# A change to a kernel

A Trainium2 kernel in Tile. Each change is traced through the code before it is run; then its result is given, and at the end why.

## The reference

~~~python
import math
import jax, jax.numpy as jnp
from jax import lax
import numpy as np
D_MODEL = 1024
BATCH = 1
SEQ = 512
DEPTH = 1
HEAD_DIM = 64
SB_HEADS = 8
DIL_PAIRS = ((128, 1), (512, 4), (2048, 16))
DIL_HEADS_PER_GROUP = 4
DIL_HEADS = DIL_HEADS_PER_GROUP * len(DIL_PAIRS)
SB_WIDTH = SB_HEADS * HEAD_DIM
DIL_WIDTH = DIL_HEADS * HEAD_DIM
DIL_OUT_WIDTH = DIL_HEADS_PER_GROUP * HEAD_DIM
IN_WIDTH = 3 * SB_WIDTH + 3 * DIL_WIDTH + 2 * D_MODEL
D_FF = ((8 * D_MODEL + 3 * 256 - 1) // (3 * 256)) * 256
Q_BLOCK = 128
RMS_EPS = 1e-6
ALIBI_MAX_BIAS = 8.0
SPLITS = tuple(int(c) for c in np.cumsum([SB_WIDTH, SB_WIDTH, SB_WIDTH, DIL_WIDTH, DIL_WIDTH, DIL_WIDTH, D_MODEL]))
kernel_name = "hybrid_stickbreak_dilated_gated"
def rms_norm(x, g):
    xf = x.astype(jnp.float32)
    y = xf * lax.rsqrt(jnp.mean(xf * xf, axis=-1, keepdims=True) + RMS_EPS) * g.astype(jnp.float32)
    return y.astype(x.dtype)
def alibi_slopes(n):
    return jnp.exp2(-ALIBI_MAX_BIAS * jnp.arange(1, n + 1, dtype=jnp.float32) / n)
def stick_breaking_attention(q, k, v):
    b, s, h, dh = q.shape
    nb = s // Q_BLOCK
    scale = 1.0 / math.sqrt(dh)
    qb = q.reshape(b, nb, Q_BLOCK, h, dh).transpose(1, 0, 3, 2, 4)
    kpos = jnp.arange(s)
    def block(args):
        q_blk, t0 = args
        z = jnp.einsum('bhqd,bkhd->bhqk', q_blk, k, preferred_element_type=jnp.float32) * scale
        tpos = t0 + jnp.arange(Q_BLOCK)
        causal = kpos[None, :] < tpos[:, None]
        log_keep = jnp.where(causal, jax.nn.log_sigmoid(-z), 0.0)
        log_after = lax.cumsum(log_keep, axis=3, reverse=True) - log_keep
        a = jnp.where(causal, jnp.exp(jax.nn.log_sigmoid(z) + log_after), 0.0)
        return jnp.einsum('bhqk,bkhd->bqhd', a.astype(v.dtype), v)
    out = lax.map(block, (qb, jnp.arange(nb) * Q_BLOCK))
    return out.transpose(1, 0, 2, 3, 4).reshape(b, s, h * dh)
def dilated_group_attention(q, k, v, window, dilation, slopes):
    b, s, h, dh = q.shape
    L = s // dilation
    w = window // dilation
    blk = w
    nb = -(-L // blk)
    lp = nb * blk
    def to_sub(t):
        t = t.reshape(b, L, dilation, h, dh).transpose(0, 2, 3, 1, 4)
        return jnp.pad(t, ((0, 0), (0, 0), (0, 0), (0, lp - L), (0, 0)))
    def band(t):
        t = jnp.pad(t, ((0, 0), (0, 0), (0, 0), (blk, 0), (0, 0))).reshape(b, dilation, h, nb + 1, blk, dh)
        return jnp.concatenate([t[:, :, :, :-1], t[:, :, :, 1:]], axis=4)
    qb = to_sub(q).reshape(b, dilation, h, nb, blk, dh)
    kb = band(to_sub(k))
    vb = band(to_sub(v))
    scores = jnp.einsum('brhnqd,brhnkd->brhnqk', qb, kb, preferred_element_type=jnp.float32) / math.sqrt(dh)
    qa = jnp.arange(blk)
    kc = jnp.arange(2 * blk)
    dist = blk + qa[:, None] - kc[None, :]
    key_idx = (jnp.arange(nb)[:, None] - 1) * blk + kc[None, :]
    valid = ((dist >= 0) & (dist <= w))[None, :, :] & (key_idx >= 0)[:, None, :]
    scores = scores - slopes[:, None, None, None] * (dist * dilation).astype(jnp.float32)
    scores = jnp.where(valid, scores, -jnp.inf)
    m = scores.max(-1)
    p = jnp.exp(scores - m[..., None])
    l = p.sum(-1)
    num = jnp.einsum('brhnqk,brhnkd->brhnqd', p, vb.astype(jnp.float32))
    def from_sub(t):
        t = t.reshape((b, dilation, h, lp) + t.shape[5:])[:, :, :, :L]
        t = jnp.moveaxis(t, 3, 1)
        return t.reshape((b, s, h) + t.shape[4:])
    return from_sub(num), from_sub(m), from_sub(l)
def dilated_mixture_attention(q, k, v):
    b, s, _, dh = q.shape
    slopes = alibi_slopes(DIL_HEADS)
    nums, ms, ls = [], [], []
    for g, (window, dilation) in enumerate(DIL_PAIRS):
        sl = slice(g * DIL_HEADS_PER_GROUP, (g + 1) * DIL_HEADS_PER_GROUP)
        n_g, m_g, l_g = dilated_group_attention(q[:, :, sl], k[:, :, sl], v[:, :, sl], window, dilation, slopes[sl])
        nums.append(n_g); ms.append(m_g); ls.append(l_g)
    m = jnp.stack(ms)
    wts = jnp.exp(m - m.max(0))
    den = (wts * jnp.stack(ls)).sum(0)
    num = (wts[..., None] * jnp.stack(nums)).sum(0)
    out = num / den[..., None]
    return out.reshape(b, s, DIL_OUT_WIDTH)
def setup_inputs(seed: int = 0) -> dict:
    key = jax.random.key(seed)
    ks = jax.random.split(key, 11)
    f32 = jnp.float32
    def nrm(k, shape, fan_in):
        return jax.random.normal(k, shape, f32) * (fan_in ** -0.5)
    return {
        "x": jax.random.normal(ks[0], (BATCH, SEQ, D_MODEL), f32),
        "norm_mix_g": 1.0 + 0.01 * jax.random.normal(ks[1], (DEPTH, D_MODEL), f32),
        "w_in": nrm(ks[2], (DEPTH, D_MODEL, IN_WIDTH), D_MODEL),
        "w_sb_up": nrm(ks[3], (DEPTH, SB_WIDTH, D_MODEL), SB_WIDTH),
        "w_dil_up": nrm(ks[4], (DEPTH, DIL_OUT_WIDTH, D_MODEL), DIL_OUT_WIDTH),
        "w_out": nrm(ks[5], (DEPTH, D_MODEL, D_MODEL), D_MODEL),
        "norm_ffn_g": 1.0 + 0.01 * jax.random.normal(ks[6], (DEPTH, D_MODEL), f32),
        "w_ffn_in": nrm(ks[7], (DEPTH, D_MODEL, 2 * D_FF), D_MODEL),
        "w_ffn_out": nrm(ks[8], (DEPTH, D_FF, D_MODEL), D_FF),
        "norm_final_g": 1.0 + 0.01 * jax.random.normal(ks[9], (D_MODEL,), f32),
    }
def reference(x, norm_mix_g, w_in, w_sb_up, w_dil_up, w_out, norm_ffn_g, w_ffn_in, w_ffn_out, norm_final_g):
    b, s, _ = x.shape
    for i in range(DEPTH):
        u = rms_norm(x, norm_mix_g[i])
        proj = u @ w_in[i]
        q_sb, k_sb, v_sb, q_dl, k_dl, v_dl, gate_sb, gate_dl = jnp.split(proj, SPLITS, axis=-1)
        heads_sb = lambda t: t.reshape(b, s, SB_HEADS, HEAD_DIM)
        heads_dl = lambda t: t.reshape(b, s, DIL_HEADS, HEAD_DIM)
        o_sb = stick_breaking_attention(heads_sb(q_sb), heads_sb(k_sb), heads_sb(v_sb))
        o_dl = dilated_mixture_attention(heads_dl(q_dl), heads_dl(k_dl), heads_dl(v_dl)).astype(x.dtype)
        y_sb = o_sb @ w_sb_up[i]
        y_dl = o_dl @ w_dil_up[i]
        merged = jax.nn.sigmoid(gate_sb) * y_sb + jax.nn.sigmoid(gate_dl) * y_dl
        x = x + merged @ w_out[i]
        u2 = rms_norm(x, norm_ffn_g[i])
        g_ff, up_ff = jnp.split(u2 @ w_ffn_in[i], 2, axis=-1)
        x = x + (jax.nn.silu(g_ff) * up_ff) @ w_ffn_out[i]
    return rms_norm(x, norm_final_g)
_drawn_inputs = setup_inputs
def setup_inputs(seed=0):
    import zlib
    import numpy as np
    out = dict(_drawn_inputs(seed))
    spreads = {}
    factors = {'norm_mix_g': 8.0, 'norm_ffn_g': 7.821, 'norm_final_g': 5.701}
    for name, (base, spread) in spreads.items():
        noise = np.random.default_rng([zlib.crc32(name.encode()), seed]).standard_normal(out[name].shape)
        drawn = base * np.exp(spread * noise) if base else spread * noise
        out[name] = __import__('jax').numpy.asarray(drawn.astype(out[name].dtype))
    for name, factor in factors.items():
        out[name] = (out[name] * factor).astype(out[name].dtype)
    return out
~~~

## The kernel

This version passes the check below.

~~~python
import math
from contextlib import ExitStack, nullcontext
import concourse.bass as bass
import concourse.bass_isa as bass_isa
import concourse.tile as tile
from concourse import mybir
from concourse._compat import with_exitstack
from concourse.masks import make_identity
F32 = mybir.dt.float32
F32R = mybir.dt.float32r
BF16 = mybir.dt.bfloat16
AF = mybir.ActivationFunctionType
ALU = mybir.AluOpType
P = 128
S = 512
D = 1024
KD = D // P
DFF = 2816
KF = DFF // P
EPS = 1e-6
NEG = -(2.0 ** 100)
NOSYNC = mybir.DependencyInfo(mybir.DependencyClass.NoSync, mybir.DependencyReason.SCHED_ONLY)
BANKS = {"proj": 2, "att": 3}
RAW, NQ, N4, N2, NS = 3, 16, 9, 6, 4
HALVES = [0, 4, 1, 5, 2, 6, 3, 7]
PARTS = [range(0, 6), range(6, 12), range(12, 18), range(18, 22)]
FFN = []
for _i in range(KF):
    FFN.append(("in", _i))
    if _i >= 6:
        _p, _j = divmod(_i - 6, 6)
        _n = [1, 1, 1, 1, 2, 2][_j] if _p < 2 else 2
        _done = sum(1 for _s in FFN if _s[0] == "out" and _s[1] == _p)
        FFN += [("out", _p, _f) for _f in range(_done, _done + _n)]
FFN += [("out", 3, _f) for _f in range(KD)]
@with_exitstack
def trunk_kernel(ctx, tc, xT, gains, w_in, w_up, w_o, w_f, w_d, bias, out):
    nc = tc.nc
    V, A, G, T = nc.vector, nc.scalar, nc.gpsimd, nc.tensor
    cp = ctx.enter_context(tc.tile_pool(name="cp", bufs=1))
    wp = ctx.enter_context(tc.tile_pool(name="wp", bufs=3))
    xp = ctx.enter_context(tc.tile_pool(name="xp", bufs=1))
    pp = ctx.enter_context(tc.tile_pool(name="pp", bufs=2, space=bass.MemoryType.PSUM))
    ppa = tc.tile_pool(name="ppa", bufs=1, space=bass.MemoryType.PSUM)
    ppool = [ppa.__enter__(), None]
    def pair(name):
        return ppool[0].tile([P, 2, S], F32, tag="att", name=name, bufs=BANKS["att"])
    def bank(tag, name):
        if tag == "proj":
            return pp.tile([P, S], F32, tag=tag, name=name, bufs=BANKS[tag])
        if ppool[1] is not None:
            return ppool[1].tile([P, S], F32, tag="att" if tag == "alpha" else "sums", name=name, bufs=BANKS["att"])
        return pair(name)[:, 0, :]
    gt = cp.tile([P, 24], F32)
    nc.scalar.dma_start(out=gt, in_=gains)
    warm = cp.tile([P, P], BF16)
    V.memset(warm, 0.0)
    pw = bank("proj", "warm")
    for _ in range(9):
        T.matmul(pw, warm, warm.unsqueeze(1).to_broadcast([P, 4, P]), start=True, stop=True)
    A.preload_act_table_set("natural_log_exp_and_others")
    chunks = []
    def add_chunks(ap, n, per):
        for i in range(n):
            chunks.append(("plain", ap[i], per))
    add_chunks(w_in, 46, 1024)
    add_chunks(w_up, 8, 768)
    for f in HALVES:
        chunks.append(("plain", w_o[f], 1024))
    for step in FFN:
        if step[0] == "in":
            i = step[1]
            chunks += [("A1", w_f[2 * i], 1024), ("S23", w_f[2 * i + 1], 1024), ("S1", None, 1024), ("S4", None, 512)]
        else:
            _, p, f = step
            chunks.append(("plain", w_d[f][:, PARTS[p][0] * P:PARTS[p][-1] * P + P], len(PARTS[p]) * P))
    first_s4 = [c[0] for c in chunks].index("S4")
    raws, parts = {}, {}
    state = {"dma": 0, "split": 0}
    def dma_chunk(i):
        kind, ap, n = chunks[i]
        if kind == "S23":
            r = fpool[0].tile([P, 3, S], F32, tag="rawu", name=f"rawu{i}", bufs=2)
            nc.sync.dma_start(out=r[:, 1:3, :].rearrange("p a n -> p (a n)"), in_=ap)
        elif ap is not None:
            r = wp.tile([P, 1024], F32, tag="raw", name=f"raw{i}", bufs=RAW)
            nc.sync.dma_start(out=r[:, :n], in_=ap)
        else:
            return
        raws[i] = r
    def split_chunk(i):
        kind, _, n = chunks[i]
        if i < len(chunks) - 1 and i != first_s4:
            hi = wp.tile([P, 1024], F32R, tag="whi", name=f"whi{i}")
            lo = wp.tile([P, 1024], F32R, tag="wlo", name=f"wlo{i}")
        else:
            pair_ = wide(f"w{i}", F32R)
            hi, lo = pair_[:, 0, :], pair_[:, 1, :]
        parts[i] = (hi, lo)
        hi, lo = hi[:, :n], lo[:, :n]
        if kind == "plain":
            r = raws.pop(i)[:, :n]
        elif kind == "A1":
            r = raws[i]
        elif kind == "S23":
            u = raws[i]
            V.tensor_tensor(out=u[:, 0, :], in0=u[:, 1, :], in1=u[:, 2, :], op=ALU.add)
            r = raws["S23"] = wide(f"s23{i}")
            V.tensor_tensor(out=r, in0=u[:, 0:2, :], in1=raws[i - 1][:, :S].unsqueeze(1).to_broadcast([P, 2, S]), op=ALU.add)
        elif kind == "S1":
            r = raws.pop(i - 1)[:, 0:3:2, :]
        else:
            r = fpool[0].tile([P, S], F32, tag="s4", name=f"s4{i}", bufs=1)
            V.tensor_tensor(out=r, in0=raws["S23"][:, 0, :], in1=raws.pop(i - 3)[:, S:], op=ALU.add)
        if kind in ("S23", "S1"):
            hi, lo = (t.rearrange("p (a n) -> p a n", a=2) for t in (hi, lo))
        state["last"] = A.copy(hi, r)
        V.tensor_tensor(out=lo, in0=r, in1=hi.bitcast(F32), op=ALU.subtract)
    def weights(i, ahead=2):
        with tc.high_priority() if i > 4 else nullcontext():
            while state["split"] <= min(i + ahead, len(chunks) - 1):
                j = state["split"]
                while state["dma"] <= min(j + (2 if chunks[j][0] == "plain" else 4), len(chunks) - 1):
                    dma_chunk(state["dma"])
                    state["dma"] += 1
                split_chunk(j)
                state["split"] += 1
        return parts[i]
    def mm3(ps, shi, slo, mhi, mlo, first, last):
        T.matmul(ps, shi, mhi, start=first, stop=False)
        T.matmul(ps, shi, mlo, start=False, stop=False)
        T.matmul(ps, slo, mhi, start=False, stop=last)
    def split_to(hi, lo, src):
        A.copy(hi, src)
        return V.tensor_tensor(out=lo, in0=src, in1=hi.bitcast(F32), op=ALU.subtract)
    xh, xl = [], []
    sqp = ctx.enter_context(tc.tile_pool(name="sqp", bufs=2))
    fpool = [None]
    g32 = cp.tile([P, KD], F32)
    def norm_split(k, x, gcol, hi, lo):
        g = gt[:, gcol + k:gcol + k + 1]
        i = A.mul(hi, x, g)
        V.scalar_tensor_tensor(out=lo, in0=x, scalar=g, in1=hi.bitcast(F32), op0=ALU.mult, op1=ALU.subtract)
        return i
    def norm_square(k, x, acc, name):
        sq = acc if k == 0 else sqp.tile([P, S], F32, tag="sq", name=f"sq{name}_{k}")
        A.activation(sq, x, AF.Square)
        if k:
            V.tensor_tensor(out=acc, in0=acc, in1=sq, op=ALU.add)
    tp = ctx.enter_context(tc.tile_pool(name="tp", bufs=1))
    attp = tc.tile_pool(name="attp", bufs=1)
    ap_ = attp.__enter__()
    def wide(name, dt=F32):
        return tp.tile([P, 2, S], dt, tag="t4", name=name, bufs=N4)
    def small(name, dt=F32):
        return ap_.tile([P, S], dt, tag="t2", name=name, bufs=N2)
    acc1 = cp.tile([P, S], F32, tag="acc", name="acc1")
    for i in range(2):
        raws[i] = wp.tile([P, 1024], F32, tag="raw", name=f"raw{i}", bufs=RAW)
        parts[i] = tuple(wp.tile([P, 1024], F32R, tag=f"w{t}", name=f"w{t}{i}") for t in ("hi", "lo"))
    state.update(dma=2, split=2)
    xw = []
    for k in range(KD):
        if k % 2 == 0:
            cs = slice(k * P, (k + 2) * P)
            for i in range(2):
                nc.sync.dma_start(out=raws[i][:, cs], in_=w_in[i][:, cs])
                if i == 0:
                    xw.append(wide(f"x{k // 2}"))
                    nc.sync.dma_start(out=xw[-1][:, 0, :], in_=xT[k])
        else:
            nc.sync.dma_start(out=xw[-1][:, 1, :], in_=xT[k])
    for k in range(KD):
        cs = slice(k * P, (k + 2) * P)
        if k % 2 == 0:
            split_to(parts[0][0][:, cs], parts[0][1][:, cs], raws[0][:, cs])
        hi = xp.tile([P, S], F32R, tag=f"xh{k}", name=f"xh{k}")
        lo = xp.tile([P, S], F32R, tag=f"xl{k}", name=f"xl{k}")
        norm_split(k, xw[k // 2][:, k % 2, :], 0, hi, lo)
        if k % 2 == 0:
            split_to(parts[1][0][:, cs], parts[1][1][:, cs], raws[1][:, cs])
        xh.append(hi)
        xl.append(lo)
    with tc.high_priority():
        weights(0)
        for x in xw:
            i = A.activation(x, x, AF.Square)
            tc.add_manual_dep(i.ins, state["last"].ins.name, NOSYNC, reason="issue order")
        V.tensor_tensor(out=xw[0], in0=xw[0], in1=xw[1], op=ALU.add)
        V.tensor_tensor(out=xw[2], in0=xw[2], in1=xw[3], op=ALU.add)
        V.tensor_tensor(out=xw[0], in0=xw[0], in1=xw[2], op=ALU.add)
        V.tensor_tensor(out=acc1, in0=xw[0][:, 0, :], in1=xw[0][:, 1, :], op=ALU.add)
    ident = cp.tile([P, P], F32)
    make_identity(nc, ident)
    idb = cp.tile([P, P], BF16)
    V.tensor_copy(idb, ident)
    ones = cp.tile([P, P], F32)
    G.memset(ones, 1.0)
    mh = cp.tile([P, 8], F32)
    G.memset(mh, -0.5)
    tri0 = small("tri0")[:, :P]
    G.memset(tri0, -1.0)
    G.affine_select(out=tri0, in_=tri0, pattern=[[-1, P]], compare_op=ALU.is_ge, fill=0.0, base=0, channel_multiplier=1)
    tri = cp.tile([P, P], F32R)
    V.tensor_copy(tri, tri0)
    mask0 = small("mask0")[:, :2 * P].rearrange("p (a b) -> p a b", a=2)
    G.memset(mask0, NEG)
    G.affine_select(out=mask0, in_=mask0, pattern=[[0, 2], [-1, P]], compare_op=ALU.is_ge, fill=0.0, base=0, channel_multiplier=1)
    mask = cp.tile([P, 2, P], BF16)
    V.tensor_copy(mask, mask0)
    def blk(t, kind, c):
        if kind == 0:
            return t[:, c * P:(c + 1) * P]
        return t.rearrange("p (i c) -> p c i", c=4)[:, c, :]
    def row_factors(acc, n, name, ps=None):
        if ps is None:
            ps = bank("att", f"ss{name}")
        for j in range(n):
            T.matmul(ps[:, j:j + 1], blk(acc, j // 4, j % 4), ones[:, 0:1], start=j == 0, stop=True, skip_group_check=True)
        ms = cp.tile([P, 8], F32, tag="ms", name=f"ms{name}", bufs=2)
        V.tensor_scalar(out=ms[:, :n], in0=ps[:, :n], scalar1=1.0 / D, scalar2=EPS, op0=ALU.mult, op1=ALU.add)
        if name == "2":
            rows["ms2"] = ms
        r = cp.tile([P, 8], F32, tag="r", name=f"r{name}")
        G.tensor_tensor(out=r[:, :n], in0=ms[:, :n], in1=mh[:, :n], op=ALU.pow)
        return r
    def broadcast_rows(r, c0, n, name, ps=None):
        if ps is None:
            ps = bank("att", f"rb{name}")
        for c in range(n):
            T.matmul(ps[:, c * P:(c + 1) * P], r[:, c0 + c:c0 + c + 1].to_broadcast([P, P]), ident, start=c == 0, stop=True, skip_group_check=True)
        return ps
    ticks, steps = [0], []
    free = [0] * BANKS["att"]
    def can_take():
        return min(free) <= ticks[0]
    def take(name):
        assert can_take()
        free.remove(min(free))
        free.append(1 << 30)
        return pair(name)
    def give(after):
        free.remove(1 << 30)
        free.append(ticks[0] + after)
    def start(gen, after=0):
        steps.append([ticks[0] + after, gen])
    def tick(n=1):
        ticks[0] += n
        for s in list(steps):
            if (s[0]() if callable(s[0]) else ticks[0] >= s[0]):
                try:
                    w = next(s[1])
                    s[0] = w if callable(w) else ticks[0] + w
                except StopIteration:
                    steps.remove(s)
    rows = {}
    def row_steps():
        p = take("rows")
        with tc.high_priority():
            rows["r1"] = row_factors(acc1, 8, "1", p[:, 0, :])
        yield 7
        give(3)
        with tc.high_priority():
            rbp = broadcast_rows(rows["r1"], 0, 4, "1", p[:, 1, :])
            rows["rb"] = cp.tile([P, S], F32, tag="rb", name="rb1")
            V.tensor_copy(rows["rb"], rbp)
    ci = [0]
    def next_weights(ahead=2):
        w = weights(ci[0], ahead)
        ci[0] += 1
        return w
    def product(ps, mh_, ml_, w, nk, first=True, last=True, k0=0, between={}):
        hi, lo = w
        for k in range(nk):
            cs = slice(k * P, (k + 1) * P)
            mm3(ps, hi[:, cs], lo[:, cs], mh_[k0 + k], ml_[k0 + k], first and k == 0, last and k == nk - 1)
            tick()
            if k in between:
                with tc.high_priority():
                    between[k]()
    def proj_feature(name, scale=None, ps=None, blocks=False):
        if ps is None:
            ps = bank("proj", f"pj{name}")
            product(ps, xh, xl, next_weights(), KD)
        rb = rows["rb"]
        o = ap_.tile([P, S], F32, tag="qk", name=name, bufs=NQ)
        view = (lambda t, out=False: t.rearrange("p (c i) -> p i c" if out else "p (i c) -> p i c", c=4)) if blocks else (lambda t, out=False: t)
        with tc.high_priority():
            if scale is None:
                V.tensor_tensor(out=view(o, True), in0=view(ps), in1=view(rb), op=ALU.mult)
            else:
                V.scalar_tensor_tensor(out=view(o, True), in0=view(ps), scalar=scale, in1=view(rb), op0=ALU.mult, op1=ALU.mult)
        return o
    def proj_token(name, kind, wide_, pairs=0):
        v = ap_.tile([P, 4, wide_], F32, tag=name, name=name)
        nk = 1024 // wide_
        if wide_ == 512:
            banks = []
            for i in range(pairs):
                while not can_take():
                    tick()
                p = take(f"pv{name}{i}")
                banks += [p[:, 0, :], p[:, 1, :]]
            banks += [bank("proj", f"pv{name}{c}") for c in range(len(banks), 4)]
            order = [(j, c) for j in range(KD // nk) for c in range(4)]
            w = {}
        else:
            w = {0: next_weights(), 1: next_weights(1)}
            order = [(j, c) for c in range(4) for j in range(KD // nk)]
            banks = {}
        for j, c in order:
            if j not in w:
                w[j] = next_weights()
            if c not in banks if wide_ != 512 else False:
                banks[c] = bank("proj", f"pv{name}{c}")
            ps = banks[c][:, :wide_]
            whi, wlo = w[j]
            for i in range(nk):
                k = j * nk + i
                cs = slice(i * wide_, (i + 1) * wide_)
                mm3(ps, blk(xh[k], kind, c), blk(xl[k], kind, c), whi[:, cs], wlo[:, cs], k == 0, k == KD - 1)
                tick()
            if j == KD // nk - 1:
                with tc.high_priority():
                    A.mul(v[:, c, :], ps, rows["r1"][:, 4 * kind + c:4 * kind + c + 1])
        for i in range(pairs if wide_ == 512 else 0):
            give(4)
        return v
    o_hi, o_lo = {}, {}
    def split_out(i, name, src):
        if i < 4:
            hi = ap_.tile([P, S], F32R, tag=f"oh{name}", name=f"oh{name}")
            lo = ap_.tile([P, S], F32R, tag=f"ol{name}", name=f"ol{name}")
        else:
            hi, lo = (ap_.tile([P, S], F32R, tag="st", name=f"o{t}{name}", bufs=NS) for t in "hl")
        split_to(hi, lo, src)
        o_hi[i], o_lo[i] = hi, lo
    hs = [slice(0, 64), slice(64, 128)]
    def sb_pair(n, q, k, v, hb, done):
        def scores(name, parts):
            ps = take(f"z{n}{name}")
            for i, (a, o) in enumerate(parts):
                for h in range(2):
                    T.matmul(ps[:, h, o:o + S - a * P], k[hs[h], a * P:(a + 1) * P], q[hs[h], a * P:], start=i == 0, stop=False, skip_group_check=True)
            for h in range(2):
                diag = ps[:, h, :].rearrange("p (a b) -> p a b", b=P)
                diag = diag[:, 0:4:3, :] if len(parts) == 2 else diag[:, 0:1, :]
                T.matmul(diag, idb, mask[:, :len(parts)], start=False, stop=False, skip_group_check=True)
            return ps
        def breaks(name, ps, w):
            new = wide if w == S else lambda nm, dt=F32: small(nm, dt).rearrange("p (h q) -> p h q", h=2)
            ps = ps[:, :, :w]
            t, hi, lo = new(f"t{n}{name}"), new(f"h{n}{name}", F32R), new(f"l{n}{name}", F32R)
            A.activation(t, ps, AF.Abs)
            A.activation(t, t, AF.Exp, scale=-1.0)
            A.activation(t, t, AF.Ln, bias=1.0)
            V.scalar_tensor_tensor(out=t, in0=ps, scalar=0.0, in1=t, op0=ALU.max, op1=ALU.add)
            split_to(hi, lo, t)
            if name != "z":
                sums[name] = new(f"s{n}{name}")
                G.partition_all_reduce(sums[name].rearrange("p h q -> p (h q)"), t.rearrange("p h q -> p (h q)"), P, bass_isa.ReduceOp.add)
            return ps, hi, lo, lambda: new(f"e{n}{name}")
        def weigh(ps, hi, lo, new):
            for m in (hi, lo):
                for h in range(2):
                    T.matmul(ps[:, h, :], tri, m[:, h, :], start=False, stop=m is lo, skip_group_check=True)
            e = new()
            A.activation(e, ps, AF.Exp)
            return e
        def side(o, lhs, rhs, first):
            for h in range(2):
                T.matmul(o[hs[h]], lhs(h), rhs[:, h, :], start=first, stop=False, skip_group_check=True)
        sums = {}
        yield can_take
        bx = breaks("x", scores("x", [(1, 0), (3, 384)]), S)
        t0 = ticks[0]
        yield 2
        yield can_take
        by = breaks("y", scores("y", [(2, 0)]), 256)
        yield 2
        yield can_take
        bz = breaks("z", scores("z", [(0, 0)]), S)
        t1 = ticks[0]
        yield max(14 - (t1 - t0), 1)
        ex = weigh(*bx)
        give(4)
        yield max(t1 + 14 - ticks[0], 3)
        ey = weigh(*by)
        give(4)
        yield 4
        ez = weigh(*bz)
        give(4)
        val = lambda a: lambda h: v()[:, a, (hb + h) * 64:(hb + h + 1) * 64]
        yield lambda: v() is not None
        yield can_take
        pb = take(f"b{n}")
        f = wide(f"f{n}").rearrange("p a b -> p (a b)")[:, 256:1024]
        for h in range(2):
            A.activation(f[hs[h], 256:768], sums["x"][hs[h], h, :], AF.Exp, scale=-1.0)
            A.activation(f[hs[h], 0:256], sums["y"][hs[h], h, :], AF.Exp, scale=-1.0)
        side(pb[:, 0, 0:256], val(2), ey, True)
        done.append(n)
        yield 3
        yield can_take
        pa = take(f"a{n}")
        side(pa[:, 1, 0:384], val(1), ex[:, :, 0:384], True)
        side(pa[:, 1, 384:512], val(3), ex[:, :, 384:512], False)
        side(pa[:, 0, :], val(0), ez, True)
        o = small(f"o{n}")
        A.copy(o[:, :P], pa[:, 0, :P])
        V.tensor_tensor(out=o[:, P:], in0=pa[:, 0, P:], in1=f[:, 256:640], op=ALU.mult)
        V.tensor_tensor(out=o[:, P:], in0=pa[:, 1, 0:384], in1=o[:, P:], op=ALU.add)
        V.tensor_tensor(out=o[:, 256:], in0=o[:, 256:], in1=f[:, 0:256], op=ALU.mult)
        V.tensor_tensor(out=o[:, 256:], in0=pb[:, 0, 0:256], in1=o[:, 256:], op=ALU.add)
        V.tensor_tensor(out=o[:, 384:], in0=o[:, 384:], in1=f[:, 640:768], op=ALU.mult)
        V.tensor_tensor(out=o[:, 384:], in0=pa[:, 1, 384:512], in1=o[:, 384:], op=ALU.add)
        give(6)
        give(6)
        split_out(n, f"s{n}", o)
    def by_token(t):
        return t.rearrange("p h (c i) -> p h i c", c=4)
    def by_block(t):
        return t.rearrange("p h (i c) -> p h i c", c=4)
    def dil_pair(n, q, k, v):
        cb = [slice(c * P, (c + 1) * P) for c in range(4)]
        tl = [None] * 4
        for g in (1, 2, 0, 3):
            yield can_take
            ps = take(f"d{n}{g}")
            gq, c0 = g % 3, g // 3
            for c in range(c0, 4):
                for h in range(2):
                    T.matmul(ps[:, h, cb[c]], k[gq][hs[h], cb[c - c0]], q[gq][hs[h], cb[c]], start=True, stop=True)
            tl[g] = wide(f"p{n}{g}")
            vt = lambda y: y[:, :, c0 * P:].rearrange("p h (c i) -> p h c i", i=P)
            V.tensor_tensor(out=vt(tl[g]), in0=vt(ps), in1=bt[:, 2 * n:2 * n + 2, g, :].unsqueeze(2).to_broadcast([P, 2, 4 - c0, P]), op=ALU.add)
            give(5)
            yield 4
        t0, t1, t2, t3 = tl
        m, mb = wide(f"m{n}"), wide(f"mb{n}")
        V.tensor_tensor(out=mb, in0=t1, in1=t2, op=ALU.max)
        V.tensor_tensor(out=by_block(m), in0=by_block(t0), in1=by_token(mb), op=ALU.max)
        V.tensor_tensor(out=m[:, :, P:], in0=m[:, :, P:], in1=t3[:, :, P:], op=ALU.max)
        flat = lambda y: y.rearrange("p h s -> p (h s)")
        G.partition_all_reduce(flat(mb), flat(m), P, bass_isa.ReduceOp.max)
        for g in (1, 2, 0, 3):
            t = tl[g]
            if g in (1, 2):
                V.tensor_tensor(out=by_token(t), in0=by_token(t), in1=by_block(mb), op=ALU.subtract)
                A.activation(t, t, AF.Exp)
            else:
                s = slice(P * (g // 3), S)
                V.tensor_tensor(out=t[:, :, s], in0=t[:, :, s], in1=mb[:, :, s], op=ALU.subtract)
                A.activation(t[:, :, s], t[:, :, s], AF.Exp)
        V.tensor_tensor(out=m, in0=t1, in1=t2, op=ALU.add)
        V.tensor_tensor(out=by_block(mb), in0=by_block(t0), in1=by_token(m), op=ALU.add)
        V.tensor_tensor(out=mb[:, :, P:], in0=mb[:, :, P:], in1=t3[:, :, P:], op=ALU.add)
        G.partition_all_reduce(flat(m), flat(mb), P, bass_isa.ReduceOp.add)
        yield 36
        yield lambda: v() is not None
        yield can_take
        pn = take(f"n{n}")
        for g in (1, 2, 0, 3):
            o = pn[:, int(g in (1, 2)), :]
            for c in range(g // 3, 4):
                for h in range(2):
                    cl = (2 * n + h) * 64
                    T.matmul(o[hs[h], cb[c]], v()[g % 3][:, c - g // 3, cl:cl + 64], tl[g][hs_all, h, cb[c]],
                             start=g < 2 and c == 0, stop=g > 1 and c == 3, skip_group_check=True)
        rl, nb = small(f"rl{n}"), small(f"nb{n}")
        for h in range(2):
            A.copy(rl[hs[h]], m[hs[h], h, :])
        A.copy(nb, pn[:, 1, :])
        V.reciprocal(rl, rl)
        nt = small(f"nt{n}")
        one = lambda t: t.unsqueeze(1)
        V.tensor_tensor(out=by_block(one(nt)), in0=by_block(one(pn[:, 0, :])), in1=by_token(one(nb)), op=ALU.add)
        V.tensor_tensor(out=rl, in0=nt, in1=rl, op=ALU.mult)
        give(6)
        split_out(4 + n, f"d{n}", rl)
    hs_all = slice(0, P)
    vals = {}
    done = []
    bt = None
    def sb_all():
        for n in range(4):
            yield lambda: f"k{n}" in vals
            yield 4
            yield from sb_pair(n, vals[f"q{n}"], vals[f"k{n}"], lambda: vals.get("vs"), 2 * n, done)
    def dil_all():
        nonlocal bt
        yield lambda: len(done) == 4
        bt = ap_.tile([P, 4, 512], F32, tag="vs", name="bt").rearrange("p a (b c) -> p a b c", b=4)
        nc.gpsimd.dma_start(out=bt.rearrange("p a b c -> p (a b c)"), in_=bias)
        yield 12
        for n in range(2):
            yield lambda: f"dk{n}2" in vals
            yield 4
            yield from dil_pair(n, [vals[f"dq{n}{g}"] for g in range(3)], [vals[f"dk{n}{g}"] for g in range(3)], lambda: vals.get("vd"))
    def project(n):
        vals[f"q{n}"] = proj_feature(f"sq{n}", 0.125)
        vals[f"k{n}"] = proj_feature(f"sk{n}")
    def project_dil(n):
        for g in range(3):
            vals[f"dq{n}{g}"] = proj_feature(f"dq{g}{n}", 0.125, blocks=g > 0)
            vals[f"dk{n}{g}"] = proj_feature(f"dk{g}{n}", blocks=g > 0)
    pf = take("first")
    first = [pf[:, i, :] for i in range(2)]
    w = [next_weights(1 - i) for i in range(2)]
    for j in range(KD):
        for i in range(2):
            cs = slice(j * P, (j + 1) * P)
            mm3(first[i], w[i][0][:, cs], w[i][1][:, cs], xh[j], xl[j], j == 0, j == KD - 1)
    def first_steps():
        yield from row_steps()
        give(3)
        vals["q0"] = proj_feature("sq0", 0.125, first[0])
        vals["k0"] = proj_feature("sk0", None, first[1])
    start(first_steps(), 10)
    start(sb_all())
    start(dil_all())
    vals["vs"] = proj_token("vs", 0, 512, 1)
    project(1)
    project(2)
    project_dil(0)
    project(3)
    vd = [proj_token("vd0", 0, 256)]
    v12 = proj_token("vd12", 1, 512, 1)
    vals["vd"] = vd + [v12[:, :, 0:256], v12[:, :, 256:512]]
    project_dil(1)
    gs, gd = [], []
    for f in range(KD):
        gs.append(proj_feature(f"gs{f}"))
        gd.append(proj_feature(f"gd{f}"))
    while steps:
        tick()
    xpair = {}
    for f in HALVES:
        if f // 2 not in xpair:
            xpair[f // 2] = wide(f"res{f // 2}")
    def res(f, n=1, cs=slice(0, S)):
        if n == 2:
            return xpair[f // 2][:, :, cs]
        return xpair[f // 2][:, f % 2, cs]
    for f in HALVES:
        nc.gpsimd.dma_start(out=res(f), in_=xT[f])
    mhi, mlo = [], []
    for f in range(KD):
        whi, wlo = next_weights()
        pu = pair(f"up{f}")
        p1, p2 = pu[:, 0, :], pu[:, 1, :]
        product(p1, o_hi, o_lo, (whi, wlo), 4)
        product(p2, o_hi, o_lo, (whi[:, 512:], wlo[:, 512:]), 2, k0=4)
        A.activation(gs[f], gs[f], AF.Sigmoid)
        A.activation(gd[f], gd[f], AF.Sigmoid)
        V.tensor_tensor(out=gs[f], in0=p1, in1=gs[f], op=ALU.mult)
        V.tensor_tensor(out=gd[f], in0=p2, in1=gd[f], op=ALU.mult)
        V.tensor_tensor(out=gs[f], in0=gs[f], in1=gd[f], op=ALU.add)
        hi = xp.tile([P, S], F32R, tag=f"xh{f}", name=f"mh{f}")
        lo = xp.tile([P, S], F32R, tag=f"xl{f}", name=f"ml{f}")
        split_to(hi, lo, gs[f])
        mhi.append(hi)
        mlo.append(lo)
    ppa.__exit__(None, None, None)
    attp.__exit__(None, None, None)
    ppool[1] = ctx.enter_context(tc.tile_pool(name="ppf", bufs=1, space=bass.MemoryType.PSUM))
    fp = ctx.enter_context(tc.tile_pool(name="fp", bufs=1))
    fpool[0] = fp
    hs = S // 2
    acc2 = cp.tile([P, S], F32, tag="acc", name="acc2")
    fh, fl = [], []
    B11, U1, B21, B22, T3, V2, T4 = range(7)
    V.tensor_scalar_mul(g32, gt[:, 16:24], math.sqrt(D))
    ng = cp.tile([P, KD], F32)
    V.tensor_scalar_mul(ng, gt[:, 8:16], -1.0)
    upper = []
    def halves(t):
        return t.rearrange("p (a n) -> p a n", a=2)
    def forms_upper(j):
        raw = fp.tile([P, 3, hs], F32, tag="form", name=f"form{j}", bufs=2)
        hi = fp.tile([P, 7, hs], F32R, tag=f"fh{j}", name=f"fh{j}")
        lo = fp.tile([P, 7, hs], F32R, tag=f"fl{j}", name=f"fl{j}")
        A.mul(raw[:, 0:2, :], halves(res(j)), gt[:, 8 + j:9 + j])
        V.tensor_tensor(out=raw[:, 2, :], in0=raw[:, 0, :], in1=raw[:, 1, :], op=ALU.subtract)
        split_to(hi[:, 0:2, :], lo[:, 0:2, :], raw[:, 0:3:2, :])
        upper.append(raw)
        fh.append(hi)
        fl.append(lo)
    def forms_lower(j):
        k = j + 4
        x, up, hi, lo = res(k), upper[j], fh[j], fl[j]
        g, n = gt[:, 8 + k:9 + k], ng[:, k:k + 1]
        raw = fp.tile([P, 3, hs], F32, tag="form2", name=f"forml{j}")
        A.mul(hi[:, 2:4, :], halves(x), g)
        V.scalar_tensor_tensor(out=raw[:, 0, :], in0=x[:, hs:], scalar=g, in1=up[:, 1, :], op0=ALU.mult, op1=ALU.subtract)
        V.scalar_tensor_tensor(out=raw[:, 1, :], in0=x[:, hs:], scalar=n, in1=up[:, 2, :], op0=ALU.mult, op1=ALU.subtract)
        V.scalar_tensor_tensor(out=raw[:, 2, :], in0=x[:, :hs], scalar=n, in1=raw[:, 1, :], op0=ALU.mult, op1=ALU.subtract)
        V.scalar_tensor_tensor(out=lo[:, 2:4, :], in0=halves(x), scalar=g, in1=hi[:, 2:4, :].bitcast(F32), op0=ALU.mult, op1=ALU.subtract)
        split_to(hi[:, 4:, :], lo[:, 4:, :], raw)
    for f in HALVES:
        x = res(f)
        ps = bank("proj", f"po{f}")
        product(ps, mhi, mlo, next_weights(), KD)
        with tc.high_priority():
            V.tensor_tensor(out=x, in0=ps, in1=x, op=ALU.add)
        with tc.high_priority():
            if f >= 4:
                forms_lower(f - 4)
            else:
                forms_upper(f)
        norm_square(f, x, acc2, "2")
    def row_sums():
        rows["r2"] = row_factors(acc2, 4, "2")
    def row_spread():
        rows["rb2"] = cp.tile([P, S], F32, tag="rb", name="rb2")
        V.tensor_copy(rows["rb2"], broadcast_rows(rows["r2"], 0, 4, "2"))
    def row_inverse():
        inv = cp.tile([P, 8], F32, tag="ms", name="msi", bufs=2)
        V.tensor_tensor(out=inv[:, :4], in0=rows["ms2"][:, :4], in1=rows["r2"][:, :4], op=ALU.mult)
        rows["inv"] = cp.tile([P, S], F32, tag="acc", name="inv")
        A.copy(rows["inv"], broadcast_rows(inv, 0, 4, "2i"))
    hh, hl, newest = {}, {}, [None]
    def hidden(i):
        pf = bank("alpha", f"pf{i}")
        pa, p6 = pf[:, :hs], pf[:, hs:]
        sums = bank("sums", f"pg{i}")
        psum, pr = sums[:, :hs], sums[:, hs:]
        w = {}
        def times(ps, unit, half, form, ks=range(4), first=False, last=False):
            hi, lo = w[unit]
            for k in ks:
                cs = slice(half * S + k * P, half * S + (k + 1) * P)
                xhi, xlo = fh[k][:, form, :], fl[k][:, form, :]
                T.matmul(ps, hi[:, cs], xhi, start=first and k == 0, stop=False, skip_group_check=True)
                T.matmul(ps, hi[:, cs], xlo, start=False, stop=False, skip_group_check=True)
                T.matmul(ps, lo[:, cs], xhi, start=False, stop=last and k == 3, skip_group_check=True)
        def kept(ps, name):
            t = fp.tile([P, hs], F32, tag=f"kept{name}", name=f"{name}{i}")
            with tc.high_priority():
                A.copy(t, ps)
            return t
        g = fp.tile([P, S], F32, tag="g", name=f"g{i}", bufs=2)
        u = fp.tile([P, S], F32, tag="u", name=f"u{i}", bufs=2)
        w[0] = next_weights()
        if i == 0:
            w[1] = next_weights()
            times(pa, 0, 0, B11, first=True)
            q1 = kept(pa, "q1")
            times(psum, 0, 1, B21, range(3), first=True)
            w[2] = next_weights()
            times(pa, 2, 0, U1)
            yv = kept(pa, "yv")
            times(pr, 1, 1, T3, range(3))
            times(p6, 1, 0, V2, range(3))
            times(psum, 0, 1, B21, [3], last=True)
            times(pr, 1, 1, T3, [3])
            q7 = kept(pr, "q7")
            times(p6, 1, 0, V2, [3])
            wv = kept(p6, "wv")
            V.tensor_tensor(out=yv, in0=yv, in1=wv, op=ALU.add)
            w[3] = next_weights()
            times(pr, 2, 1, T4, last=True)
            times(pa, 3, 0, B22, last=True)
            V.tensor_tensor(out=g[:, hs:], in0=pa, in1=wv, op=ALU.add)
            V.tensor_tensor(out=wv, in0=wv, in1=q1, op=ALU.add)
        else:
            times(pa, 0, 0, B11, first=True)
            q1 = kept(pa, "q1")
            times(psum, 0, 1, B21, first=True, last=True)
            w[1] = next_weights()
            times(pa, 1, 0, V2)
            wv = kept(pa, "wv")
            times(pr, 1, 1, T3)
            q7 = kept(pr, "q7")
            if i == 1:
                row_sums()
            if i == 4:
                row_inverse()
            w[2] = next_weights()
            times(pa, 2, 0, U1)
            yv = kept(pa, "yv")
            times(pr, 2, 1, T4, last=True)
            if i == 1:
                row_spread()
                yield
            w[3] = next_weights()
            times(pa, 3, 0, B22, last=True)
        V.tensor_tensor(out=g[:, :hs], in0=psum, in1=q1, op=ALU.add)
        V.scalar_tensor_tensor(out=u[:, hs:], in0=q7, scalar=-1.0, in1=yv, op0=ALU.mult, op1=ALU.subtract)
        V.scalar_tensor_tensor(out=u[:, :hs], in0=pr, scalar=-1.0, in1=wv, op0=ALU.mult, op1=ALU.subtract)
        if i == 0:
            yield
            V.tensor_tensor(out=g, in0=g, in1=rows["rb2"], op=ALU.mult)
        else:
            rb2 = rows["rb2"]
            V.tensor_tensor(out=g[:, :hs], in0=g[:, :hs], in1=rb2[:, :hs], op=ALU.mult)
            V.tensor_tensor(out=g[:, hs:], in0=pa, in1=rb2[:, hs:], op=ALU.mult)
        A.activation(g, g, AF.Silu)
        V.tensor_tensor(out=g, in0=g, in1=u, op=ALU.mult)
        n = i % 12
        if n < KD:
            hi = xp.tile([P, S], F32R, tag=f"xh{n}", name=f"hh{i}")
            lo = xp.tile([P, S], F32R, tag=f"xl{n}", name=f"hl{i}")
        else:
            h = wide(f"h{i}", F32R)
            hi, lo = h[:, 0, :], h[:, 1, :]
        newest[0] = split_to(hi, lo, g)
        hh[i], hl[i] = hi, lo
    lsq = fp.tile([P, S], F32, tag="lsq", name="lsq")
    def down(f, p, w, cs=slice(0, S)):
        ps = bank("proj", f"pd{p}{f}")[:, cs]
        ks = PARTS[p]
        product(ps, [hh[k][:, cs] for k in ks], [hl[k][:, cs] for k in ks], w, len(ks))
        x = res(f, 1, cs)
        if p == 0:
            i = V.tensor_tensor(out=x, in0=x, in1=rows["inv"], op=ALU.mult)
            tc.add_manual_dep(i.ins, newest[0].ins.name, NOSYNC, reason="issue order")
            if f == KD - 1:
                A.activation(rows["inv"], rows["inv"], AF.Square, scale=math.sqrt(EPS * D / P))
        V.tensor_tensor(out=x, in0=ps, in1=x, op=ALU.add)
        if p < 3:
            return
        if f < KD - 1:
            sq = sqp.tile([P, S], F32, tag="sq", name=f"sq3_{f}")
            A.activation(sq[:, cs], x, AF.Square)
            G.tensor_tensor(out=rows["inv"][:, cs], in0=rows["inv"][:, cs], in1=sq[:, cs], op=ALU.add)
        else:
            A.activation(lsq[:, cs], x, AF.Square)
        A.mul(x, x, g32[:, f:f + 1])
    def half_sums(half):
        ps = bank("att", f"ss3{half}")
        for t in (rows["inv"], lsq):
            for c in range(2):
                T.matmul(ps[:, c:c + 1], t[:, half * hs + c * P:half * hs + (c + 1) * P], ones[:, 0:1], start=t is not lsq and c == 0, stop=t is lsq, skip_group_check=True)
        r = cp.tile([P, 8], F32, tag="r", name=f"r3{half}")
        ms = cp.tile([P, 8], F32, tag="ms", name=f"ms3{half}", bufs=2)
        with tc.high_priority():
            A.copy(ms[:, :2], ps[:, :2])
            G.tensor_tensor(out=r[:, :2], in0=ms[:, :2], in1=mh[:, :2], op=ALU.pow)
        return r
    def scale_rows(half, rb3, parts):
        cs = slice(half * hs, (half + 1) * hs)
        for f, n in parts:
            y = res(f, n, cs) if n == 2 else res(f, 1, cs).unsqueeze(1)
            V.tensor_tensor(out=y, in0=y, in1=rb3.unsqueeze(1).to_broadcast([P, n, hs]), op=ALU.mult)
        for i, (f, n) in enumerate(parts):
            (nc.scalar if half and i % 2 else nc.sync).dma_start(out=out[half, :, f:f + n, :], in_=res(f, n, cs) if n == 2 else res(f, 1, cs).unsqueeze(1))
    def half_spread(half, r):
        return broadcast_rows(r, 0, 2, f"3{half}")[:, :hs]
    def keep_clock(n):
        pw = bank("proj", f"warm{n}")
        for _ in range(n):
            T.matmul(pw, warm, warm.unsqueeze(1).to_broadcast([P, 4, P]), start=True, stop=True)
    waiting = []
    order = tc.manual_schedule(engines={mybir.EngineType.PE})
    order.__enter__()
    for step in FFN:
        if step[0] == "in":
            waiting.append(hidden(step[1]))
            if next(waiting[-1], "end") == "end":
                waiting.pop()
            if step[1] == 1:
                for gen in waiting:
                    next(gen, None)
        elif step[1] < 3 or step[2] < 4:
            down(step[2], step[1], next_weights())
    ws = [next_weights(3 - j) for j in range(4)]
    for half in range(2):
        for f in range(4, KD):
            down(f, 3, ws[f - 4], slice(half * hs, (half + 1) * hs))
            if half and f == 4:
                r3 = half_sums(0)
            if half and f == 6:
                rb3 = half_spread(0, r3)
    scale_rows(0, rb3, [(0, 2), (2, 2), (4, 2), (6, 2)])
    keep_clock(5)
    r3 = half_sums(1)
    keep_clock(4)
    scale_rows(1, half_spread(1, r3), [(0, 2), (2, 2), (4, 2), (6, 1), (7, 1)])
    order.__exit__(None, None, None)
def _layout(inputs, np):
    def feature(w, cols):
        k = w.shape[0] // P
        return w[:, cols].reshape(k, P, P).transpose(1, 0, 2).reshape(P, k * P)
    def token(w, wide):
        n = D * wide // (P * 1024)
        return list(w.reshape(n, D // (P * n), P, wide).transpose(0, 2, 1, 3).reshape(n, P, 1024))
    def fb(c0, i):
        return slice(c0 + i * P, c0 + (i + 1) * P)
    w = inputs["w_in"][0]
    ch = []
    def sb(n):
        return [feature(w, fb(0, n)), feature(w, fb(512, n))]
    def dil(n):
        return [feature(w, fb(c, 2 * g + n)) for g in range(3) for c in (1536, 2304)]
    ch += sb(0) + token(w[:, 1024:1536], 512) + sb(1) + sb(2) + dil(0) + sb(3)
    ch += token(w[:, 3072:3328], 256) + token(w[:, 3328:3840], 512) + dil(1)
    for f in range(KD):
        ch.append(feature(w, fb(3840, f)))
        ch.append(feature(w, fb(4864, f)))
    wf, wd = inputs["w_ffn_in"][0], inputs["w_ffn_out"][0]
    fch = []
    for i in range(KF):
        fch.append(feature(wf, fb(0, i)))
        fch.append(feature(wf, fb(DFF, i)))
    up = [np.concatenate([feature(inputs["w_sb_up"][0], fb(0, f)), feature(inputs["w_dil_up"][0], fb(0, f))], axis=1) for f in range(KD)]
    gains = [inputs[n].reshape(KD, P).transpose(1, 0) for n in ("norm_mix_g", "norm_ffn_g", "norm_final_g")]
    return {
        "in_xT_dram": inputs["x"][0].transpose(1, 0).reshape(KD, P, S),
        "in_gains_dram": np.concatenate(gains, axis=1),
        "in_w_in_dram": np.stack(ch),
        "in_w_up_dram": np.stack(up),
        "in_w_out_dram": np.stack([feature(inputs["w_out"][0], fb(0, f)) for f in range(KD)]),
        "in_w_ffn_in_dram": np.stack(fch),
        "in_w_ffn_out_dram": np.stack([feature(wd, fb(0, f)) for f in range(KD)]),
    }
def _alibi(np):
    slopes = np.exp2(-8.0 * np.arange(1, 13, dtype=np.float32) / np.float32(12)).astype(np.float32)
    kk, qq = np.arange(P)[:, None], np.arange(P)[None, :]
    t = np.zeros((P, 4, 4, P), np.float32)
    for h in range(4):
        same = (kk % 4) == (qq % 4)
        cases = [
            (slopes[h], qq - kk, qq >= kk, 1),
            (slopes[4 + h], qq - kk, qq >= kk, 4),
            (slopes[8 + h], qq // 4 - kk // 4, same & (qq >= kk), 16),
            (slopes[h], P + qq - kk, kk >= qq, 1),
        ]
        for g, (sl, dist, ok, dil) in enumerate(cases):
            t[:, h, g, :] = np.where(ok, -(sl * (dist * dil).astype(np.float32)), np.float32(-1e30))
    return t.reshape(P, 16 * P)
def kernel(**inputs):
    import numpy as np
    import concourse.bacc as bacc
    from concourse.bass_utils import run_bass_kernel_spmd
    inputs = {n: np.asarray(a) for n, a in inputs.items()}
    arrays = {n: np.ascontiguousarray(a) for n, a in _layout(inputs, np).items()}
    arrays["in_bias_dram"] = _alibi(np)
    nc = bacc.Bacc("TRN2", target_bir_lowering=False, num_devices=1)
    args = [nc.dram_tensor(n, a.shape, mybir.dt.from_np(a.dtype), kind="ExternalInput").ap() for n, a in arrays.items()]
    args.append(nc.dram_tensor("out_0_dram", (2, P, KD, S // 2), F32, kind="ExternalOutput").ap())
    with tile.TileContext(nc, schedule_with_timeline_sim=True) as tc:
        trunk_kernel(tc, *args)
    r = run_bass_kernel_spmd(nc, [arrays], core_ids=[0])
    got = r.results[0]["out_0_dram"]
    return np.ascontiguousarray(got.transpose(0, 3, 2, 1)).reshape(1, S, D)
~~~

## The check

Each version is built for the chip and then run in the instruction-level simulator with its race detector on. The run must end, and the outputs must be finite and agree with the reference within bounds. A version can fail by a data race, a semaphore race, a deadlock, NaN or inf, wrong values, a read of memory that it has not written, or a refusal by the build. The simulator fills memory that was never written with NaN and refuses most reads of bytes that still belong to an earlier tile. Tile gives a tile its slot at its first write; tiles of one tag take their slots in the order in which the code first writes them, while other ready work may be reordered; a deadlock over slots is found when the kernel is built.

## Change 1, to the kernel above

~~~diff
--- before.py
+++ after.py
@@ -18,7 +18,6 @@
 DFF = 2816
 KF = DFF // P
 EPS = 1e-6
-NEG = -(2.0 ** 100)
 NOSYNC = mybir.DependencyInfo(mybir.DependencyClass.NoSync, mybir.DependencyReason.SCHED_ONLY)
 BANKS = {"proj": 2, "att": 3}
 RAW, NQ, N4, N2, NS = 3, 16, 9, 6, 4
@@ -192,8 +191,6 @@
         V.tensor_tensor(out=acc1, in0=xw[0][:, 0, :], in1=xw[0][:, 1, :], op=ALU.add)
     ident = cp.tile([P, P], F32)
     make_identity(nc, ident)
-    idb = cp.tile([P, P], BF16)
-    V.tensor_copy(idb, ident)
     ones = cp.tile([P, P], F32)
     G.memset(ones, 1.0)
     mh = cp.tile([P, 8], F32)
@@ -203,11 +200,6 @@
     G.affine_select(out=tri0, in_=tri0, pattern=[[-1, P]], compare_op=ALU.is_ge, fill=0.0, base=0, channel_multiplier=1)
     tri = cp.tile([P, P], F32R)
     V.tensor_copy(tri, tri0)
-    mask0 = small("mask0")[:, :2 * P].rearrange("p (a b) -> p a b", a=2)
-    G.memset(mask0, NEG)
-    G.affine_select(out=mask0, in_=mask0, pattern=[[0, 2], [-1, P]], compare_op=ALU.is_ge, fill=0.0, base=0, channel_multiplier=1)
-    mask = cp.tile([P, 2, P], BF16)
-    V.tensor_copy(mask, mask0)
     def blk(t, kind, c):
         if kind == 0:
             return t[:, c * P:(c + 1) * P]
@@ -342,11 +334,11 @@
             for i, (a, o) in enumerate(parts):
                 for h in range(2):
                     T.matmul(ps[:, h, o:o + S - a * P], k[hs[h], a * P:(a + 1) * P], q[hs[h], a * P:], start=i == 0, stop=False, skip_group_check=True)
-            for h in range(2):
-                diag = ps[:, h, :].rearrange("p (a b) -> p a b", b=P)
-                diag = diag[:, 0:4:3, :] if len(parts) == 2 else diag[:, 0:1, :]
-                T.matmul(diag, idb, mask[:, :len(parts)], start=False, stop=False, skip_group_check=True)
             return ps
+        def causal(name, t):
+            for o in (0, 384) if name == "x" else (0,):
+                d = t[:, :, o:o + P]
+                G.affine_select(out=d, in_=d, pattern=[[0, 2], [1, P]], compare_op=ALU.is_ge, fill=0.0, base=-1, channel_multiplier=-1)
         def breaks(name, ps, w):
             new = wide if w == S else lambda nm, dt=F32: small(nm, dt).rearrange("p (h q) -> p h q", h=2)
             ps = ps[:, :, :w]
@@ -355,17 +347,19 @@
             A.activation(t, t, AF.Exp, scale=-1.0)
             A.activation(t, t, AF.Ln, bias=1.0)
             V.scalar_tensor_tensor(out=t, in0=ps, scalar=0.0, in1=t, op0=ALU.max, op1=ALU.add)
+            causal(name, t)
             split_to(hi, lo, t)
             if name != "z":
                 sums[name] = new(f"s{n}{name}")
                 G.partition_all_reduce(sums[name].rearrange("p h q -> p (h q)"), t.rearrange("p h q -> p (h q)"), P, bass_isa.ReduceOp.add)
-            return ps, hi, lo, lambda: new(f"e{n}{name}")
-        def weigh(ps, hi, lo, new):
+            return name, ps, hi, lo, lambda: new(f"e{n}{name}")
+        def weigh(name, ps, hi, lo, new):
             for m in (hi, lo):
                 for h in range(2):
                     T.matmul(ps[:, h, :], tri, m[:, h, :], start=False, stop=m is lo, skip_group_check=True)
             e = new()
             A.activation(e, ps, AF.Exp)
+            causal(name, e)
             return e
         def side(o, lhs, rhs, first):
             for h in range(2):
~~~

### Trace

1. The diff, hunk by hunk.
 - The constant `NEG` goes.
 - `idb` (bf16 identity, pool `cp`) and its copy go. `ident` stays.
 - `mask0` (tag `t2`), its memset and its select, and the bf16 `mask` (pool `cp`) go.
 - In `scores`, the two matmuls per call that added `mask` to the diagonal blocks of `ps` go.
 - A new `causal(name, t)` runs a GpSimd `affine_select` in place on 128-column blocks, at 0 and 384 for "x" and at 0 otherwise.
 - `breaks` calls `causal(name, t)` before `split_to`, and its return tuple gains `name`.
 - `weigh` takes `name` and calls `causal(name, e)` after the `Exp`.

2. Removed names. `NEG` was read only by `mask0`, and `idb` and `mask` only by the removed matmuls. `broadcast_rows` reads `ident`, still written by `make_identity`. `bx`, `by` and `bz` are five-tuples and `weigh` takes five parameters. Every name resolves.

3. Is the predicate the same? Before, NEG was kept where `p - q >= 0`, so key p was masked for query q when p >= q. Now the expression is `-1 - p + q >= 0`, which keeps the value where q > p and fills 0.0 elsewhere. At p=0, q=0 it is -1, filled. At p=0, q=1 it is 0, kept. At p=127, q=127 it is -1, filled. This matches the reference's `kpos < tpos`.

4. Are the blocks the same?
 - For "x" the parts are (1,0) and (3,384). Key block 1 meets queries 128..511 in columns 0..383, with its diagonal at 0..127. Key block 3 meets queries 384..511 in columns 384..511, all diagonal. The starts 0 and 384 are right.
 - For "y" the tile is [128, 2, 256] with the diagonal at 0..127.
 - For "z" it is [128, 2, 512] with the diagonal at 0..127.
 - Each `d` is [128, 2, 128], agreeing with the pattern `[[0, 2], [1, P]]`.

5. Operands. `t` and `e` are fp32 SBUF tiles. The Trainium skill's PSUM page bars GpSimd from PSUM; no new operand lies there. `ps` is read only by ScalarE and VectorE, as before.

6. PSUM flags without the mask matmuls. For "x" the part at i=0 has `start=True` and writes columns 0..383 of each bank. The part at i=1 has `start=False` at columns 384..511, whose bits were just cleared, so it overwrites. The `tri` matmuls then add over all 512 columns, or over 256 for "y", since `breaks` slices `ps[:, :, :w]`. Every column they add to was written by a score matmul. The group closes at `stop=m is lo`.

7. Ordering of the new accesses. `t` is written by VectorE, then by the GpSimd select, then read by `A.copy(hi, src)`, by the VectorE subtraction and by `partition_all_reduce`. These go through one tile, so Tile records each dependency. Could the all-reduce take stale bytes from another Q7 core, since consecutive Pool instructions are no barrier? The read after the select's write is a recorded dependency on `t`, and Tile generates the semaphores. For `e`, ScalarE writes, GpSimd selects, and TensorE reads in `side`; again one tile.

8. Slots. `causal` allocates nothing. Tag `t2` loses one early tile of six slots, and `cp` shrinks. The order of first writes in `t4` and `t2` is otherwise unchanged. PSUM slots tagged `att` are freed after the `Exp` of `weigh` reads `ps`, which does not wait for the later select on `e`. The select before the split needs only `t`. No cycle of slot waits appears.

9. Is the break sum unchanged? Before, a masked score near -2^100 gave `max(z,0) + ln(1+exp(-|z|))` = 0. Now the select writes exactly 0. Hence `hi`, `lo` and the all-reduce sums agree with the old ones, and causal entries of `ps` get the same value.

10. What does `ps` hold at masked positions when `weigh` exponentiates it? `tri` is -1 where k' >= k. For a masked k >= q every k' >= k is masked too, so its `t` is 0 and the added sum is 0. `ps` there stays the raw score z. Before, it was about -2^100 and the `Exp` gave 0. Now `A.activation(e, ps, AF.Exp)` computes exp(z), with no bound on z.

11. How big is z? The `factors` dictionary multiplies `norm_mix_g` by 8, so each normalised entry has rms about 8. `w_in` has standard deviation 1024^-0.5, so each entry of q and k has standard deviation about 8. A dot product over 64 entries has standard deviation 8 · 8 · 8 = 512; `proj_feature` scales q by 0.125, leaving about 64. fp32 exp overflows above about 88.7, some 1.4 standard deviations, so roughly 8 percent of masked scores exceed it. With 8 heads and four diagonal blocks of 8256 masked entries each, about 264,000 entries, around 20,000 become +inf. This holds on every schedule and starts with the first pair's `ex`.

12. Do causal positions overflow too? There the value is z - softplus(z) - later terms, at most about 0, so exp is at most about 1. In `breaks` the exponent is -|z|. The infinities are confined to masked positions.

13. Does the inf reach the output? The select follows on `e` and replaces those entries with 0.0 by predicate, not by multiplication, so `side` would read finite data. The output alone would then probably be right. However, an inf has been written to SBUF by the `Exp` and read by the select. The printed lines do not show whether the simulator stops at a non-finite intermediate; a failure by NaN or inf is listed without limiting it to the output.

14. Weighing. Predicate, blocks, flags, ordering and slots all close. The one fault is certain on every schedule: `Exp` is taken of unmasked scores before the mask, overflowing to inf at thousands of positions. The expected failure is a non-finite value on the way, in the first `weigh`. The remaining doubt is that the later select erases it before any consumer uses it, which would pass if only outputs are examined.

Verdict before the run: it produces NaN or inf (chance of passing: 33 in 100).

### Result

The version produced NaN or inf.

~~~text
NonfiniteError: dt.float32@z0y_401_set:[[1024, 128], [512, 2], [1, 256]]_acted has 1366 nonfinite elements, 2.0843505859375%
~~~

## Trying a fix

Steps 10 and 11 found this fault. The message names `z0y`, shape [128, 2, 256]; its 1366 nonfinite elements are 2.08 percent of 65536 and 8.3 percent of that tile's 16512 masked scores. The repair must mask the exponent before `Exp`, in SBUF because GpSimd cannot reach PSUM.

~~~diff
--- before.py
+++ after.py
@@ -336,8 +336,8 @@
                     T.matmul(ps[:, h, o:o + S - a * P], k[hs[h], a * P:(a + 1) * P], q[hs[h], a * P:], start=i == 0, stop=False, skip_group_check=True)
             return ps
-        def causal(name, t):
+        def causal(name, t, fill=0.0):
             for o in (0, 384) if name == "x" else (0,):
                 d = t[:, :, o:o + P]
-                G.affine_select(out=d, in_=d, pattern=[[0, 2], [1, P]], compare_op=ALU.is_ge, fill=0.0, base=-1, channel_multiplier=-1)
+                G.affine_select(out=d, in_=d, pattern=[[0, 2], [1, P]], compare_op=ALU.is_ge, fill=fill, base=-1, channel_multiplier=-1)
         def breaks(name, ps, w):
             new = wide if w == S else lambda nm, dt=F32: small(nm, dt).rearrange("p (h q) -> p h q", h=2)
@@ -359,6 +359,7 @@
                     T.matmul(ps[:, h, :], tri, m[:, h, :], start=False, stop=m is lo, skip_group_check=True)
             e = new()
-            A.activation(e, ps, AF.Exp)
-            causal(name, e)
+            A.copy(e, ps)
+            causal(name, e, -1e30)
+            A.activation(e, e, AF.Exp)
             return e
         def side(o, lhs, rhs, first):
~~~

Masked exponents become -1e30 before `Exp`, so their weights are exactly 0, and causal exponents stay near or below 0. The fp32 copy changes no value and still frees `ps`. The new risk is the order of work: `Exp` on ScalarE now waits for a GpSimd select that may queue behind an all-reduce. No tile is added and the dependencies form a chain, so a slot deadlock looks unlikely. Chance of passing: 88 in 100.

The patched version passed the check.

The run confirms that masking a copy in SBUF before `Exp` removes the non-finite values; the patched version was not run on a chip. This cures the fault and keeps the matmuls out. It gives up the `Exp` straight from `ps`: a ScalarE copy is added, and `Exp` waits for the select. "The repair must mask the exponent before `Exp`, in SBUF" is too strong: bounding the exponent would also keep `Exp` finite.

## Why change 1 failed

The rule that decides, that a non-finite activation result fails even where a later select overwrites it, comes from the message. Before the change the matmuls with `mask` protected these lines: they put masked scores near -2^100, where `Exp` gives 0. On a chip (not run) `e` would likely also hold inf, but the next reader, the select with `fill=0.0`, overwrites it before `side`, so the output is likely unharmed.

The trace in hindsight. Steps 10 and 11 decided it. Step 11's "starts with the first pair's `ex`", repeated in step 14 as "in the first `weigh`", does not fit the place reported: the message points to `ey`. Why that tile was reported before "x" is not shown; likely the scheduler reordered ready work. The result settles the doubt of steps 13 and 14: the simulator stops at a non-finite activation result, although a later select would overwrite it.

To carry over. When a causal mask is moved from before an `Exp` to after it, bound the unmasked argument with the test's input scales: an overflow at positions zeroed later still fails this check at the activation.
